# A change to a kernel

A Trainium2 kernel in Tile. Each change is traced through the code before it is run; then its result is given, and at the end why.

## The inputs

From the reference program:

~~~python
D_MODEL = 2048
BATCH = 1
SEQ = 256
DEPTH = 2
MEM_LEN = 256
CHUNK = 64
CONV_K = 4
NORM_EPS = 1e-6
L2_EPS = 1e-6
N_EVEN = (DEPTH + 1) // 2
N_ODD = DEPTH // 2
A_HEADS = 8
A_DK = 128
A_DV = D_MODEL // 2 // A_HEADS
A_QK = A_HEADS * A_DK
A_V = A_HEADS * A_DV
B_HEADS = 8
B_DK = 128
B_DV = D_MODEL // 2 // B_HEADS
B_QK = B_HEADS * B_DK
B_V = B_HEADS * B_DV
HY_SIZES = (A_QK, A_QK, A_V, A_V, B_QK, B_QK, B_V, B_V, B_HEADS, B_HEADS)
HY_PROJ = sum(HY_SIZES)
HY_MIX = A_V + B_V
SSD_DINNER = 2 * D_MODEL
SSD_HEADDIM = 64
SSD_HEADS = SSD_DINNER // SSD_HEADDIM
SSD_GROUPS = 8
SSD_DSTATE = 128
SSD_CONV_DIM = SSD_DINNER + 2 * SSD_GROUPS * SSD_DSTATE
SSD_PROJ = SSD_DINNER + SSD_CONV_DIM + SSD_HEADS
XA_HEADS = 4
XA_HEAD_DIM = 128
XA_DIM = XA_HEADS * XA_HEAD_DIM
D_FF = ((8 * D_MODEL + 3 * 256 - 1) // (3 * 256)) * 256
kernel_name = 'hybrid_hgrn2_gdn_ssd_trunk'
_drawn_inputs = setup_inputs
def setup_inputs(seed: int = 0) -> dict:
    key = jax.random.key(seed)
    ks = jax.random.split(key, 32)
    return {
        'x': _normal(ks[0], (BATCH, SEQ, D_MODEL), 1.0),
        'mem': _normal(ks[1], (BATCH, MEM_LEN, D_MODEL), 1.0),
        'norm_mix': _gain(ks[2], (DEPTH, D_MODEL)),
        'norm_xattn': _gain(ks[3], (DEPTH, D_MODEL)),
        'norm_mem': _gain(ks[4], (DEPTH, D_MODEL)),
        'norm_ffn': _gain(ks[5], (DEPTH, D_MODEL)),
        'norm_final': _gain(ks[6], (D_MODEL,)),
        'hy_w_in': _dense(ks[7], (N_EVEN, D_MODEL, HY_PROJ)),
        'hgrn_lb_logits': _normal(ks[8], (N_EVEN + 1, A_QK), 0.1),
        'hgrn_norm': _gain(ks[9], (N_EVEN, A_V)),
        'gdn_conv_w': _normal(ks[10], (N_EVEN, CONV_K, B_QK + B_QK + B_V), CONV_K ** -0.5),
        'gdn_a_log': _a_log(ks[11], (N_EVEN, B_HEADS)),
        'gdn_dt_bias': _dt_bias(ks[12], (N_EVEN, B_HEADS)),
        'gdn_norm': _gain(ks[13], (N_EVEN, B_V)),
        'hy_w_out': _dense(ks[14], (N_EVEN, HY_MIX, D_MODEL)),
        'ssd_w_in': _dense(ks[15], (N_ODD, D_MODEL, SSD_PROJ)),
        'ssd_conv_w': _normal(ks[16], (N_ODD, CONV_K, SSD_CONV_DIM), CONV_K ** -0.5),
        'ssd_conv_b': _normal(ks[17], (N_ODD, SSD_CONV_DIM), 0.02),
        'ssd_dt_bias': _dt_bias(ks[18], (N_ODD, SSD_HEADS)),
        'ssd_a_log': _a_log(ks[19], (N_ODD, SSD_HEADS)),
        'ssd_d': 1.0 + _normal(ks[20], (N_ODD, SSD_HEADS), 0.1),
        'ssd_norm': _gain(ks[21], (N_ODD, SSD_DINNER)),
        'ssd_w_out': _dense(ks[22], (N_ODD, SSD_DINNER, D_MODEL)),
        'xa_wq': _dense(ks[23], (DEPTH, D_MODEL, XA_DIM)),
        'xa_wk': _dense(ks[24], (DEPTH, D_MODEL, XA_DIM)),
        'xa_wv': _dense(ks[25], (DEPTH, D_MODEL, XA_DIM)),
        'xa_wo': _dense(ks[26], (DEPTH, XA_DIM, D_MODEL)),
        'ffn_w_gate': _dense(ks[27], (DEPTH, D_MODEL, D_FF)),
        'ffn_w_up': _dense(ks[28], (DEPTH, D_MODEL, D_FF)),
        'ffn_w_down': _dense(ks[29], (DEPTH, D_FF, D_MODEL)),
    }
def setup_inputs(seed=0):
    import zlib
    import numpy as np
    out = dict(_drawn_inputs(seed))
    spreads = {}
    factors = {'norm_xattn': 8.0,
     'norm_mem': 8.0,
     'norm_ffn': 2.794,
     'norm_final': 2.785,
     'hgrn_lb_logits': 8.0,
     'hgrn_norm': 5.421,
     'gdn_norm': 5.556,
     'ssd_conv_b': 3.218,
     'ssd_norm': 4.342}
    for name, (base, spread) in spreads.items():
        noise = np.random.default_rng([zlib.crc32(name.encode()), seed]).standard_normal(out[name].shape)
        drawn = base * np.exp(spread * noise) if base else spread * noise
        out[name] = jnp.asarray(drawn.astype(out[name].dtype))
    for name, factor in factors.items():
        out[name] = (out[name] * factor).astype(out[name].dtype)
    return out
~~~

## The kernel

This version passes the check below.

~~~python
from contextlib import ExitStack
import numpy as np
import concourse.bass as bass
import concourse.tile as tile
from concourse import mybir
from concourse._compat import with_exitstack
F32 = mybir.dt.float32
F32R = mybir.dt.float32r
U32 = mybir.dt.uint32
I32 = mybir.dt.int32
AF = mybir.ActivationFunctionType
ALU = mybir.AluOpType
AX = mybir.AxisListType
PSUM = bass.MemoryType.PSUM
P = 128
D = 2048
T = 256
KT = D // P
DFF = 5632
EPS = 1e-6
COLS = {}
_n = 0
for _name, _w in (("norm_mix", 32), ("norm_xattn", 32), ("norm_mem", 32), ("norm_ffn", 32), ("norm_final", 16),
                  ("lb", 16), ("hgrn_norm", 8), ("gdn_conv", 96), ("gdn_norm", 8),
                  ("ssd_conv", 192), ("ssd_conv_b", 48), ("ssd_norm", 32), ("ssd_d", 32),
                  ("gdn_a_log", 8), ("gdn_dt_bias", 8), ("ssd_a_log", 64), ("ssd_dt_bias", 64)):
    COLS[_name] = (_n, _w)
    _n += _w
NCOLS = _n
C_ID, C_GT, C_LE = 0, 128, 256
C_LV = 384
LEVELS = (1, 2, 4, 8, 16, 32, 64)
BLOCKS = {
    "hy_w_in": [(0, KT, n, 512) for n in range(0, 8192, 512)] + [(0, KT, 8080, P)],
    "hy_w_out": [(k, nk, n, 512) for k, nk in ((8, 4), (12, 4), (0, 4), (4, 4)) for n in range(0, D, 512)],
    "ssd_w_in": ([(0, KT, n, 512) for n in range(0, 8192, 512)] + [(0, KT, n, 512) for n in range(8192, 10240, 512)]
                 + [(0, KT, 10176, P)]),
    "ssd_w_out": [(k, KT, n, 512) for k in (0, KT) for n in range(0, D, 512)],
    "xa_wq": [(0, KT, 0, 512)], "xa_wk": [(0, KT, 0, 512)],
    "xa_wv": [(0, KT, 0, 512)],
    "xa_wo": [(0, 4, n, 512) for n in range(0, D, 512)],
    "ffn_w_gate": [(0, KT, n, 512) for n in range(0, DFF, 512)],
    "ffn_w_up": [(0, KT, n, 512) for n in range(0, DFF, 512)],
    "ffn_w_down": ([(k, nk, n, 512) for k, nk in ((0, 16), (16, 16), (32, 12)) for n in range(0, 1536, 512)]
                   + [(0, 16, 1536, 512), (16, 16, 1536, 512)]
                   + [(32, 12, n, 256) for n in (1536, 1792)]),
}
FIRST = {}
for _name, _blocks in BLOCKS.items():
    _t = 0
    for _k, _nk, _c, _w in _blocks:
        FIRST[_name, _k, _c, _w] = _t
        _t += _nk * _w // 1024
BUFS = {"b2": 4, "tmp": 2, "sm": 2}
NCST = C_LV + 128 * len(LEVELS)
def constants():
    a = np.arange(P)[:, None]
    b = np.arange(P)[None, :]
    parts = [a == b, a > b, a <= b]
    for s in LEVELS:
        parts.append(((b // s) % 2 == 1) & (a // s == b // s - 1))
    return np.concatenate([p.astype(np.float32) for p in parts], axis=1)
@with_exitstack
def trunk(ctx: ExitStack, tc: tile.TileContext, A: dict, out: bass.AP):
    nc = tc.nc
    pe, act, dve, pool = nc.tensor, nc.scalar, nc.vector, nc.gpsimd
    cp = ctx.enter_context(tc.tile_pool(name="const", bufs=1))
    wp = ctx.enter_context(tc.tile_pool(name="w", bufs=4))
    up = ctx.enter_context(tc.tile_pool(name="u", bufs=16))
    mp = ctx.enter_context(tc.tile_pool(name="m", bufs=1))
    dp = ctx.enter_context(tc.tile_pool(name="d", bufs=1, space=bass.MemoryType.DRAM))
    pa = ctx.enter_context(tc.tile_pool(name="pa", bufs=4, space=PSUM))
    pt = ctx.enter_context(tc.tile_pool(name="pt", bufs=1, space=PSUM))
    pm = ctx.enter_context(tc.tile_pool(name="pm", bufs=3, space=PSUM))
    cols = cp.tile([P, NCOLS], F32, name="cols")
    nc.scalar.dma_start(cols[:, 0:KT], A["cols"][:, 0:KT])
    warm = cp.tile([P, 1], F32, name="warm")
    pool.memset(warm, 1.0)
    act.activation(warm, warm, AF.Square)
    cst = cp.tile([P, C_LV], F32, name="cst")
    ident = cst[:, C_ID:C_ID + P]
    le = cst[:, C_LE:C_LE + P]
    eps = cp.tile([P, 1], F32, name="eps")
    pool.memset(eps, EPS)
    mr = cp.tile([P, 2, P], F32R, name="mr")
    gt_r, ones_r = mr[:, 0, :], mr[:, 1, :]
    gt, ones = gt_r.bitcast(F32), ones_r.bitcast(F32)
    def later(ins):
        return tc.keep_in_program_order(ins)
    def constants_in():
        later(nc.sync.dma_start(cst, A["cst"][:, 0:C_LV]))
        later(nc.sync.dma_start(cols[:, KT:], A["cols"][:, KT:]))
        dve.tensor_copy(gt_r, cst[:, C_GT:C_GT + P])
        dve.tensor_scalar(ones_r, ident, 0.0, 1.0, op0=ALU.mult, op1=ALU.add)
    def col(name, i=0, n=1):
        o = COLS[name][0] + i
        return cols[:, o:o + n]
    def mm(o, lhsT, rhs, start=True, stop=True):
        return pe.matmul(o, lhsT=lhsT, rhs=rhs, start=start, stop=stop, skip_group_check=True)
    def tt(e, o, a, b, op):
        e.tensor_tensor(o, a, b, op=op)
    def stt(o, a, s, b, op0, op1):
        dve.scalar_tensor_tensor(o, a, s, b, op0=op0, op1=op1)
    def t4(tag, shape, dt=F32):
        return mp.tile(shape, dt, name=tag, tag=tag, bufs=BUFS.get(tag, 1))
    def psb(shape=None):
        return pm.tile(shape or [P, 512], F32, name="mx", tag="mx")
    def log_exp_tables():
        tc.keep_in_program_order(act.preload_act_table_set("natural_log_exp_and_others"))
    def rsqrt(o, x, n, eps=EPS):
        shape = list(o.shape)
        tag = "b2" if shape[-1] > 8 else "sm"
        v, w = t4(tag, shape), t4(tag, shape)
        if isinstance(eps, float):
            dve.tensor_scalar(v, x, 1.0 / n, eps, op0=ALU.mult, op1=ALU.add)
        else:
            stt(v, x, 1.0 / n, eps, ALU.mult, ALU.add)
        dve.tensor_scalar(o.bitcast(I32), v.bitcast(I32), -0.5, float(0x5F3759DF), op0=ALU.mult, op1=ALU.add)
        for _ in range(3):
            tt(dve, w, o, o, ALU.mult)
            stt(w, w, -0.5, v, ALU.mult, ALU.mult)
            stt(o, w, 1.5, o, ALU.add, ALU.mult)
    def split(hi, lo, src):
        act.copy(hi, src)
        tt(dve, lo, src, hi.bitcast(F32), ALU.subtract)
    def wtiles(W, k0, nk, n0, n):
        step = 1024 // n
        name, layer = W
        t = FIRST[name, k0, n0, n]
        for kg in range(0, nk, step):
            raw = wp.tile([P, step, n], F32, name="wr", tag="wr", bufs=4)
            nc.sync.dma_start(raw, A[name][layer, t + kg // step].rearrange("p (k n) -> p k n", n=n))
            wh = wp.tile([P, step, n], F32R, name="wh", tag="wh")
            wl = wp.tile([P, step, n], F32R, name="wl", tag="wl")
            split(wh, wl, raw)
            for kk in range(step):
                yield kg + kk, wh[:, kk, :], wl[:, kk, :]
    def wstat(W, n0, u):
        acc = pa.tile([P, T], F32, name="acc", tag="acc")
        for k, wh, wl in wtiles(W, 0, KT, n0, P):
            xh, xl = u[k // 4][0][:, k % 4, :], u[k // 4][1][:, k % 4, :]
            mm(acc, wh, xh, k == 0, False)
            mm(acc, wh, xl, False, False)
            mm(acc, wl, xh, False, k == KT - 1)
        return acc
    stream = []
    def xstat(W, n0, n, u, *rows):
        accs = [pa.tile([P, n], F32, name="acc", tag="acc") for _ in range(2)]
        rows = rows or ((0, KT),)
        nk = sum(r[1] for r in rows)
        tiles = (t[1:] for r in rows for t in wtiles(W, *r, n0, n))
        for k, (wh, wl) in enumerate(tiles):
            for a in range(2):
                xh = u[k // 4][0][:, k % 4, a * P:(a + 1) * P]
                xl = u[k // 4][1][:, k % 4, a * P:(a + 1) * P]
                mm(accs[a], xh, wh, k == 0, False)
                mm(accs[a], xh, wl, False, False)
                stream.append(mm(accs[a], xl, wh, False, k == nk - 1))
        return accs
    def utiles():
        return (up.tile([P, 4, T], F32R, name="u", tag="u"), up.tile([P, 4, T], F32R, name="u", tag="u"))
    class Lazy(list):
        def __init__(self, make):
            super().__init__()
            self.make = make
        def __getitem__(self, i):
            while len(self) <= i:
                self.make(len(self))
            return super().__getitem__(i)
    class SquareSum:
        def __init__(self):
            self.s = cp.tile([P, T], F32, name="ss", tag="ss", bufs=2)
            self.first = True
        def add(self, src):
            for i in range(2):
                q = t4("b2", [P, 2, T])
                act.activation(q, src[:, 2 * i:2 * i + 2], AF.Square)
                if self.first:
                    tt(dve, self.s, q[:, 0], q[:, 1], ALU.add)
                    self.first = False
                else:
                    tt(dve, q[:, 0], q[:, 0], q[:, 1], ALU.add)
                    tt(dve, self.s, self.s, q[:, 0], ALU.add)
        def column(self, n):
            r = cp.tile([P, 2], F32, name="r", tag="r", bufs=2)
            ps = psb([P, 2])
            for a in range(2):
                mm(ps[:, a:a + 1], self.s[:, a * P:(a + 1) * P], ones[:, 0:1])
            rsqrt(r, ps, n)
            return r
    class Norm:
        def __init__(self, gain, load, r=None):
            self.gain = gain
            self.load = load
            self.u = Lazy(self.block)
            self.ss = None if r else SquareSum()
            self.r = r
        def block(self, nb):
            src = self.load(nb)
            hi, lo = utiles()
            for c in range(4):
                g = col(self.gain[0], self.gain[1] + nb * 4 + c)
                act.activation(hi[:, c], src[:, c], AF.Copy, scale=g)
                stt(lo[:, c], src[:, c], g, hi[:, c].bitcast(F32), ALU.mult, ALU.subtract)
            self.u.append((hi, lo))
            if self.ss:
                self.ss.add(src)
                if nb == 3:
                    self.column()
        def column(self):
            if self.r is None:
                self.r = self.ss.column(D)
            elif callable(self.r):
                self.r = self.r()
            return self.r
    h = [cp.tile([P, 2, 512], F32, name=f"h{nb}") for nb in range(4)]
    def turned(src, i, ps=None):
        if ps is None:
            ps = psb([P, 2, T])
        for x in range(2):
            c = 2 * i + x
            for a in range(2):
                pe.transpose(ps[:, x, a * P:(a + 1) * P], src[a][:, c * P:(c + 1) * P], ident)
        return ps
    class RowNorm:
        def __init__(self, gain):
            self.gain = gain
            self.u = []
            self.ss = cp.tile([P, 2, 4], F32, name="rss", tag="rss", bufs=2)
            self.r = None
        def block(self, nb, src):
            op = utiles()
            hi, lo = op
            for i in range(2):
                ps = turned((src[:, 0], src[:, 1]), i)
                for x in range(2):
                    c = 2 * i + x
                    g = col(self.gain[0], self.gain[1] + nb * 4 + c)
                    act.activation(hi[:, c], ps[:, x], AF.Copy, scale=g)
                    stt(lo[:, c], ps[:, x], g, hi[:, c].bitcast(F32), ALU.mult, ALU.subtract)
            self.u.append(op)
            self.squares(nb, src)
        def squares(self, nb, src):
            for a in range(2):
                act.activation(t4("b2", [P, 512]), src[:, a], AF.Square, accum_out=self.ss[:, a, nb:nb + 1])
        def column(self):
            if self.r is None:
                self.r = cp.tile([P, 2], F32, name="r", tag="r", bufs=2)
                s = t4("sm", [P, 2])
                dve.tensor_reduce(s, self.ss, axis=AX.X, op=ALU.add)
                rsqrt(self.r, s, D)
            return self.r
    def blk(W, nb):
        return W[nb * 512:(nb + 1) * 512, :].rearrange("(k p) t -> p k t", p=P)
    def behind(ins, other):
        tc.add_manual_dep(getattr(ins, "ins", ins), getattr(other, "ins", other).name, mybir.DependencyInfo(
            mybir.DependencyClass.NoSync, mybir.DependencyReason.DATA), reason="order")
    def project(W, u, rows, done=None, parts=None):
        for nb in range(4):
            n = 256 if nb == 3 and (W[0], rows[0][0], nb * 512, 512) not in FIRST else 512
            for c in range(0, 512, n):
                for a, acc in enumerate(xstat(W, nb * 512 + c, n, u, *rows)):
                    hb = h[nb][:, a, c:c + n]
                    tt(dve, hb, hb, acc, ALU.add)
                    if parts:
                        parts(nb, a, c, n)
            if done:
                done(nb)
    def softplus(o, x, shape):
        e = t4("b2", shape)
        w = t4("b2", shape)
        c = t4("b2", shape)
        act.activation(e, x, AF.Abs)
        act.activation(e, e, AF.Exp, scale=-1.0)
        dve.tensor_scalar(w, e, 1.0, None, op0=ALU.add)
        dve.tensor_scalar(c, w, -1.0, None, op0=ALU.add)
        tt(dve, c, e, c, ALU.subtract)
        act.activation(w, w, AF.Ln)
        act.activation(e, w, AF.Exp, scale=-1.0)
        tt(dve, c, c, e, ALU.mult)
        tt(dve, c, c, w, ALU.add)
        stt(o, x, 0.0, c, ALU.max, ALU.add)
    def conv(c, x, w):
        act.activation(c, x, AF.Copy, scale=w[:, 3:4])
        for s in range(1, 4):
            stt(c[:, s:T], x[:, 0:T - s], w[:, 3 - s:4 - s], c[:, s:T], ALU.mult, ALU.add)
    def evict(o, accs, r, func):
        with tc.high_priority():
            for a in range(2):
                act.activation(o[a], accs[a], func, scale=r[:, a:a + 1])
                if func == AF.Sigmoid:
                    stt(o[a], accs[a], r[:, a:a + 1], o[a], ALU.mult, ALU.mult)
    def rows(N, W, n0, func=AF.Copy, first=None):
        accs = xstat(W, n0, 512, N.u)
        if first:
            first()
        r = N.column()
        o = t4("raw", [P, 2, 512])
        o = [o[:, 0], o[:, 1]]
        evict(o, accs, r, func)
        return o
    def columns(N, W, n0, func=AF.Copy, first=None):
        o = rows(N, W, n0, func, first)
        for i in range(2):
            yield i, turned(o, i, pt.tile([P, 2, T], F32, name="tn", tag="tn"))
    def heads_by_token(N, W, n0, c0):
        s = t4("w", [P, T])
        act.copy(s, wstat(W, n0, N.u))
        ps = psb([P, 2, P])
        for a in range(2):
            pe.transpose(ps[:, a], s[:, a * P:(a + 1) * P], ident)
        return ps[:, :, c0:P]
    def decays(gs, h0, pool_e):
        gs, cj = gs
        E = t4(pool_e, [P, 4, 3, P])
        gle = []
        for a in range(2):
            g2 = t4("tmp", [P, 2, 4, P], F32R)
            for q in range(2):
                tt(dve, g2[:, q], gs[q][:, a, h0:h0 + 4].bitcast(F32).unsqueeze(2).to_broadcast([P, 4, P]),
                   le.unsqueeze(1).to_broadcast([P, 4, P]), ALU.mult)
            gle.append(g2)
        p00, p01, p11 = psb([P, 4, P]), psb([P, 4, P]), psb([P, 4, P])
        mm(p00, gt_r, gle[0][:, 0], True, False)
        mm(p00, gt_r, gle[0][:, 1], False, True)
        act.activation(E[:, :, 0, :], p00, AF.Exp)
        mm(p01, ones_r, gle[1][:, 0], True, False)
        mm(p01, ones_r, gle[1][:, 1], False, True)
        for m in range(4):
            act.activation(E[:, m, 1, :], p01[:, m], AF.Exp, bias=cj[:, h0 + m:h0 + m + 1])
        mm(p11, gt_r, gle[1][:, 0], True, False)
        mm(p11, gt_r, gle[1][:, 1], False, True)
        act.activation(E[:, :, 2, :], p11, AF.Exp)
        return E
    def decay_parts(gT, n):
        gh, gl = t4("gh", [P, 2, n], F32R), t4("gl", [P, 2, n], F32R)
        split(gh, gl, gT)
        cj = t4("cj", [P, n])
        ps = psb([P, n])
        mm(ps, gt, gT[:, 0, :])
        dve.tensor_copy(cj, ps)
        return (gh, gl), cj
    def head_norm(o_ps, gate, yT, eps):
        ms = cp.tile([P, 2, 4], F32, name="hms", tag="hms", bufs=1)
        for a in range(2):
            sq = t4("b2", [P, 4, P])
            act.activation(sq, o_ps[a], AF.Square)
            dve.tensor_reduce(ms[:, a], sq, axis=AX.X, op=ALU.add)
        rsqrt(ms, ms, P, eps)
        for a in range(2):
            y = t4("b2", [P, 4, P])
            for m in range(4):
                stt(y[:, m], o_ps[a][:, m], ms[:, a, m:m + 1], gate[:, a, m * P:(m + 1) * P], ALU.mult, ALU.mult)
            for m in range(4):
                pe.transpose(yT[m // 2][:, m % 2, a * P:(a + 1) * P], y[:, m], ident)
    def head_out(yT, norm, g):
        hi, lo = utiles()
        for m in range(4):
            w = col(norm, g * 4 + m)
            ps = yT[m // 2][:, m % 2, :]
            act.activation(hi[:, m, :], ps, AF.Copy, scale=w)
            stt(lo[:, m, :], ps, w, hi[:, m, :].bitcast(F32), ALU.mult, ALU.subtract)
        return hi, lo
    def operand_home():
        o = up.tile([P, 2, 512], F32, name="uf", tag="u")
        pool.memset(o[:, 0, 0:1], 0.0)
        return o
    def gate_rows(N, W, n0, func=AF.Silu, tag="gate", n=512):
        o = t4(tag, [P, 2, 512]) if isinstance(tag, str) else tag
        for c in range(0, 512, n):
            accs = xstat(W, n0 + c, n, N.u)
            evict([o[:, a, c:c + n] for a in range(2)], accs, N.column(), func)
        return o
    def hybrid(N, nxt):
        W = ("hy_w_in", 0)
        lv = t4("big", [P, len(LEVELS) + 1, P])
        mask64 = lv[:, len(LEVELS), :].rearrange("p (a b) -> p a b", a=2)
        pool.memset(mask64, 1.0)
        pool.memset(mask64[:, :, 0:1], 0.0)
        def small_heads():
            ps = heads_by_token(N, W, 8080, 112)
            r = N.column()
            bt, gT = t4("bt", [P, 2, 8]), t4("gT", [P, 2, 8])
            na = cp.tile([P, 8], F32, name="na8")
            act.activation(na, col("gdn_a_log", 0, 8), AF.Exp)
            for a in range(2):
                act.activation(bt[:, a], ps[:, a, 0:8], AF.Sigmoid, scale=r[:, a:a + 1])
                stt(gT[:, a], ps[:, a, 8:16], r[:, a:a + 1], col("gdn_dt_bias", 0, 8), ALU.mult, ALU.add)
            softplus(gT, gT, [P, 2, 8])
            stt(gT, gT, -1.0, na.unsqueeze(1).to_broadcast([P, 2, 8]), ALU.mult, ALU.mult)
            return decay_parts(gT, 8), bt
        def conv_in(j, g, o):
            for i, ps in columns(N, W, 4096 + 1024 * j + 512 * g, first=constants_in if (j, g) == (1, 0) else None):
                for x in range(2):
                    m = 2 * i + x
                    conv(o[:, m, :], ps[:, x], col("gdn_conv", 4 * (8 * j + 4 * g + m), 4))
        d_m, d_x, d_t = [dp.tile([8, P + 1, P], F32, name=f"scratch{i}", tag=f"scratch{i}") for i in range(3)]
        def square(d, a):
            return d[4 * a:4 * a + 4, 0:P, :].rearrange("m j i -> j m i")
        def blocks(d):
            v = d.rearrange("x r c -> x (r c)").rearrange("x (b q) -> x b q", b=8)[:, :, 0:16 * P]
            return v.rearrange("x b (r c) -> x b r c", c=P)[:, :, :, 0:16]
        def levels_in():
            later(nc.sync.dma_start(lv[:, 0:len(LEVELS)], A["cst"][:, C_LV:NCST].rearrange("p (l n) -> p l n", n=P)))
            zero = t4("b2", [P, 4, P])
            pool.memset(zero, 0.0)
            for d in (d_x, d_t):
                for a in range(2):
                    nc.gpsimd.dma_start(square(d, a), zero)
        heads, inverse = [], []
        def gdn(g):
            kq = t4("kq", [P, 4, 2, T])
            nps = psb([P, 2, 2, 4])
            E = None
            for j, dst in ((1, 0), (0, 1)):
                c = kq[:, :, dst, :]
                conv_in(j, g, c)
                if j and not heads:
                    heads.extend(small_heads())
                elif not j:
                    E = decays(heads[0], 4 * g, "D")
                    for b in (0, 2):
                        tt(dve, E[:, :, b, :], E[:, :, b, :], le.unsqueeze(1).to_broadcast([P, 4, P]), ALU.mult)
                act.activation(c, c, AF.Silu)
                sq = t4("tmp", [P, 4, T])
                act.activation(sq, c, AF.Square)
                for a in range(2):
                    for m in range(4):
                        mm(nps[:, dst, a, m:m + 1], sq[:, m, a * P:(a + 1) * P], ones[:, 0:1])
            if g == 0:
                levels_in()
            nv, rk = t4("nv", [P, 2, 2, 4]), t4("rk", [P, 2, 4])
            dve.tensor_scalar(nv, nps, EPS, None, op0=ALU.add)
            rsqrt(rk, nps[:, 0], 1)
            tt(dve, nv[:, 0], nv[:, 0], rk, ALU.mult)
            tt(dve, rk, rk, rk, ALU.mult)
            tt(dve, rk, rk, heads[1][:, :, 4 * g:4 * g + 4], ALU.mult)
            dve.tensor_scalar(nv[:, 1], nv[:, 1], EPS * P, None, op0=ALU.mult)
            c = t4("cv", [P, 4, T])
            conv_in(2, g, c)
            act.activation(c, c, AF.Silu)
            v = t4("vt", [P, 2, 4, P])
            for a in range(2):
                ps = psb([P, 4, P])
                for m in range(4):
                    pe.transpose(ps[:, m], c[:, m, a * P:(a + 1) * P], ident)
                tt(dve, v[:, a], ps, nv[:, 0, a].unsqueeze(2).to_broadcast([P, 4, P]), ALU.mult)
            gate = gate_rows(N, W, 7168 + 512 * g)
            M = t4("MD", [P, 4, 3, P])
            for m in range(4):
                p0 = psb([P, 2, 2, P])
                mm(p0, kq[:, m, 0, 0:P], kq[:, m])
                p1 = psb([P, 2, P])
                mm(p1, kq[:, m, 0, P:T], kq[:, m, :, P:T])
                b0, b1 = rk[:, 0, m:m + 1], rk[:, 1, m:m + 1]
                stt(M[:, m, 0:2], p0[:, 0], b0, E[:, m, 0:2], ALU.mult, ALU.mult)
                stt(M[:, m, 2], p1[:, 0], b1, E[:, m, 2], ALU.mult, ALU.mult)
                stt(E[:, m, 0:2], p0[:, 1], b0, E[:, m, 0:2], ALU.mult, ALU.mult)
                stt(E[:, m, 2], p1[:, 1], b1, E[:, m, 2], ALU.mult, ALU.mult)
            for a in range(2):
                nc.gpsimd.dma_start(square(d_m, a), M[:, :, 2 * a, :])
            U = t4("b2", [64, 16, 16])
            nc.gpsimd.dma_start(U, blocks(d_m))
            x = t4("b2", [64, 2, 16, 16])
            w = t4("b2", [64, 16, 16])
            pool.memset(x, 0.0)
            pool.memset(x[:, 0].rearrange("p a b -> p (a b)")[:, ::17], 1.0)
            for k in range(15):
                n, r = 15 - k, k + 1
                o, e = x[:, 0, 0:r, r:16], w[:, 0:r, r:16]
                tt(dve, e, x[:, 0, 0:r, k:r].to_broadcast([64, r, n]),
                   U[:, k:r, r:16].to_broadcast([64, r, n]), ALU.mult)
                tt(dve, o, o, e, ALU.subtract)
            dve.tensor_copy(x[:, 1].rearrange("p a b -> p b a"), x[:, 0])
            X = t4("X", [P, 2, 4, P])
            XT = t4("XT", [P, 2, 4, P])
            for q, (d, t) in enumerate(((d_x, X), (d_t, XT))):
                nc.gpsimd.dma_start(blocks(d), x[:, q])
                for a in range(2):
                    nc.gpsimd.dma_start(t[:, a], square(d, a))
            for li, s in enumerate(LEVELS):
                if s < 16:
                    continue
                mb = lv[:, li, :].unsqueeze(1).to_broadcast([P, 4, P])
                for a in range(2):
                    B = t4("b2", [P, 4, P])
                    tt(dve, B, M[:, :, 2 * a, :], mb, ALU.mult)
                    ps = psb([P, 4, P])
                    for m in range(4):
                        ins = mm(ps[:, m], B[:, m], XT[:, a, m])
                        if (s, a, m) == (16, 0, 0):
                            inverse.append(ins)
                    R = t4("b2", [P, 4, P])
                    act.copy(R, ps)
                    pX = psb([P, 4, P])
                    for m in range(4):
                        mm(pX[:, m], R[:, m], X[:, a, m])
                    if s < 64:
                        pT = psb([P, 4, P])
                        for m in range(4):
                            mm(pT[:, m], X[:, a, m], R[:, m])
                    tt(dve, X[:, a], X[:, a], pX, ALU.subtract)
                    if s < 64:
                        tt(dve, XT[:, a], XT[:, a], pT, ALU.subtract)
            w = t4("w", [P, 2, 4, P])
            ps = psb([P, 4, P])
            for m in range(4):
                mm(ps[:, m], X[:, 0, m], v[:, 0, m])
            act.copy(w[:, 0], ps)
            ps = psb([P, 4, P])
            for m in range(4):
                mm(ps[:, m], M[:, m, 1], w[:, 0, m])
            tt(dve, v[:, 1], v[:, 1], ps, ALU.subtract)
            ps = psb([P, 4, P])
            for m in range(4):
                mm(ps[:, m], X[:, 1, m], v[:, 1, m])
            act.copy(w[:, 1], ps)
            return finish(g, w, gate, lambda m: E[:, m, 0], lambda m: E[:, m, 1], lambda m: E[:, m, 2], "gdn_norm", nv[:, 1])
        def finish(g, v, gate, S00, S01, S11, norm, eps):
            os = [psb([P, 4, P]) for _ in range(2)]
            for m in range(4):
                mm(os[0][:, m], S00(m), v[:, 0, m])
            for m in range(4):
                mm(os[1][:, m], S01(m), v[:, 0, m], True, False)
                mm(os[1][:, m], S11(m), v[:, 1, m], False, True)
            yT = [psb([P, 2, T]) for _ in range(2)]
            head_norm(os, gate, yT, eps)
            return head_out(yT, norm, g)
        def hgrn(g):
            kq = t4("kq", [P, 2, 4, T])
            lf = t4("tmp", [P, 4, T])
            for i, ps in columns(N, W, 1024 + 512 * g):
                act.activation(lf[:, 2 * i:2 * i + 2], ps, AF.Sigmoid)
                act.activation(kq[:, 0, 2 * i:2 * i + 2], ps, AF.Sigmoid, scale=-1.0)
            for m in range(4):
                dve.tensor_scalar(kq[:, 0, m], kq[:, 0, m], lb[:, 1, 4 * g + m:4 * g + m + 1], None, op0=ALU.mult)
            for i, ps in columns(N, W, 512 * g, AF.Sigmoid):
                act.copy(kq[:, 1, 2 * i:2 * i + 2], ps)
            gate = gate_rows(N, W, 3072 + 512 * g, AF.Sigmoid, "gate" if g else homes[0])
            G = t4("cv", [P, 4, T])
            for m in range(4):
                l0, l1 = lb[:, 0, 4 * g + m:4 * g + m + 1], lb[:, 1, 4 * g + m:4 * g + m + 1]
                act.activation(lf[:, m], lf[:, m], AF.Ln, bias=l0, scale=l1)
                for a in range(2):
                    sl = slice(a * P, (a + 1) * P)
                    dve.tensor_tensor_scan(G[:, m, sl], lv[:, len(LEVELS), :], lf[:, m, sl], 0.0,
                                           op0=ALU.mult, op1=ALU.add)
            k, q = kq[:, 0], kq[:, 1]
            S = t4("D", [P, 12, P])
            for i in range(2):
                ps = psb([P, 4, P])
                for x in range(4):
                    m, a = i * 2 + x // 2, x % 2
                    sl = slice(a * P, (a + 1) * P)
                    mm(ps[:, x], k[:, m, sl], q[:, m, sl])
                tt(dve, S[:, 4 * i:4 * i + 4], ps, ident.unsqueeze(1).to_broadcast([P, 4, P]), ALU.mult)
            for li, s in enumerate(LEVELS):
                nb = 1024 // (2 * s)
                vw = lambda t: t.rearrange("p h (b two s) -> p (h b) two s", two=2, s=s)
                Xl = t4("tmp", [P, 4, T])
                Xv, Gv = vw(Xl), vw(G)
                ref = Gv[:, :, 0, s - 1:s].to_broadcast([P, nb, s])
                tt(dve, Xv[:, :, 0, :], ref, Gv[:, :, 0, :], ALU.subtract)
                if s < 64:
                    tt(dve, Xv[:, :, 1, :], Gv[:, :, 1, :], ref, ALU.subtract)
                    act.activation(Xl, Xl, AF.Exp)
                else:
                    act.activation(Xv[:, :, 0, :], Xv[:, :, 0, :], AF.Exp)
                    act.activation(Xv[:, :, 1, :], Gv[:, :, 1, :], AF.Exp)
                tt(dve, Xv[:, :, 0, :], Xv[:, :, 0, :], vw(k)[:, :, 0, :], ALU.mult)
                tt(dve, Xv[:, :, 1, :], Xv[:, :, 1, :], vw(q)[:, :, 1, :], ALU.mult)
                ps = psb([P, 8, 64])
                for x in range(8):
                    m, a = x // 2, x % 2
                    xa = Xl[:, m, a * P:(a + 1) * P]
                    mm(ps[:, x].rearrange("p (b s) -> p b s", s=s), xa,
                       xa.rearrange("p (b two s) -> p b two s", two=2, s=s)[:, :, 1, :])
                right = lambda t: t.rearrange("p x (b two s) -> p x b two s", two=2, s=s)[:, :, :, 1, :]
                msk = right(lv[:, li, :].unsqueeze(1))
                dve.copy_predicated(right(S[:, 0:8]), msk.to_broadcast([P, 8, 64 // s, s]).bitcast(U32),
                                    ps.rearrange("p x (b s) -> p x b s", s=s))
            Xl = t4("tmp", [P, 4, T])
            G4 = G.rearrange("p h (a two s) -> p h a two s", a=2, two=2)
            tt(dve, G4[:, :, :, 1, :], G4[:, :, :, 1, :], G4[:, :, :, 0, 63:64].to_broadcast([P, 4, 2, 64]), ALU.add)
            tt(dve, Xl[:, :, 0:P], G[:, :, P - 1:P].to_broadcast([P, 4, P]), G[:, :, 0:P], ALU.subtract)
            act.activation(Xl[:, :, 0:P], Xl[:, :, 0:P], AF.Exp)
            act.activation(Xl[:, :, P:T], G[:, :, P:T], AF.Exp)
            tt(dve, Xl[:, :, 0:P], Xl[:, :, 0:P], k[:, :, 0:P], ALU.mult)
            tt(dve, Xl[:, :, P:T], Xl[:, :, P:T], q[:, :, P:T], ALU.mult)
            ps = psb([P, 4, P])
            for m in range(4):
                mm(ps[:, m], Xl[:, m, 0:P], Xl[:, m, P:T])
            act.copy(S[:, 8:12], ps)
            v = gate_rows(N, W, 2048 + 512 * g, AF.Copy, "vt" if g else homes[1]).rearrange("p a (m d) -> p a m d", m=4)
            return finish(g, v, gate, lambda m: S[:, 2 * m], lambda m: S[:, 8 + m], lambda m: S[:, 2 * m + 1],
                          "hgrn_norm", EPS)
        yb = [gdn(0)]
        homes = [operand_home(), operand_home()]
        yb.append(gdn(1))
        lg = col("lb", 0, 16)
        mx = cp.tile([P, 8], F32, name="lbm")
        e2 = cp.tile([P, 2, 8], F32, name="lbe")
        lb = cp.tile([P, 2, 8], F32, name="lbs")
        tt(dve, mx, lg[:, 0:8], lg[:, 8:16], ALU.max)
        tt(dve, e2, lg.rearrange("p (r c) -> p r c", r=2), mx.unsqueeze(1).to_broadcast([P, 2, 8]), ALU.subtract)
        act.activation(e2, e2, AF.Exp)
        tt(dve, mx, e2[:, 0], e2[:, 1], ALU.add)
        dve.reciprocal(mx, mx)
        tt(dve, lb[:, 0], e2[:, 0], mx, ALU.mult)
        dve.tensor_scalar(lb[:, 1], lb[:, 0], -1.0, 1.0, op0=ALU.mult, op1=ALU.add)
        Wo = ("hy_w_out", 0)
        ya = [hgrn(0)]
        at = len(stream)
        project(Wo, yb[:1], ((8, 4),))
        behind(inverse[1], stream[at + 15])
        ya.append(hgrn(1))
        project(Wo, yb[1:] + ya[:1], ((12, 4), (0, 4)))
        keys = memory_keys(0)
        project(Wo, ya[1:], ((4, 4),), lambda nb: nxt.block(nb, h[nb]))
        return keys
    mem_r = []
    def memory_keys(layer):
        def load_mem(nb):
            raw = wp.tile([P, 4, T], F32, name="wr", tag="wr", bufs=4)
            nc.sync.dma_start(raw, blk(A["memT"], nb))
            return raw
        M = Norm(("norm_mem", 16 * layer), load_mem, mem_r[0] if mem_r else None)
        k = t4("X", [P, 4, T])
        for i, ps in columns(M, ("xa_wk", layer), 0):
            act.copy(k[:, 2 * i:2 * i + 2], ps)
        if not mem_r:
            mem_r.append(cp.tile([P, 2], F32, name="mem_r"))
            dve.tensor_copy(mem_r[0], M.column())
        return M, k
    def xattn(layer, N, nxt, keys=None):
        q = t4("cv", [P, 4, T])
        for i, ps in columns(N, ("xa_wq", layer), 0):
            act.copy(q[:, 2 * i:2 * i + 2], ps)
        M, k = keys or memory_keys(layer)
        pT = [t4(tg, [P, 4, T]) for tg in ("D", "MD")]
        pr = t4("kq", [P, 2, 4, T])
        sc = float(P) ** -0.5
        sm = cp.tile([P, 2, 4], F32, name="xsm", tag="xsm")
        mx = cp.tile([P, 2, 4], F32, name="xmx", tag="xmx")
        for a in range(2):
            for i in range(2):
                ps = psb([P, 2, T])
                for x in range(2):
                    m = 2 * i + x
                    mm(ps[:, x], q[:, m, a * P:(a + 1) * P], k[:, m])
                mi = mx[:, a, 2 * i:2 * i + 2]
                dve.tensor_reduce(mi, ps, axis=AX.X, op=ALU.max)
                dve.tensor_scalar(mi, mi, -sc, None, op0=ALU.mult)
                for x in range(2):
                    m = 2 * i + x
                    act.activation(pr[:, a, m], ps[:, x], AF.Exp, bias=mx[:, a, m:m + 1], scale=sc,
                                   accum_out=sm[:, a, m:m + 1])
        for a in range(2):
            dve.reciprocal(sm[:, a], sm[:, a])
            tt(dve, pr[:, a], pr[:, a], sm[:, a].unsqueeze(2).to_broadcast([P, 4, T]), ALU.mult)
            for b in range(2):
                ps = psb([P, 4, P])
                for m in range(4):
                    pe.transpose(ps[:, m], pr[:, a, m, b * P:(b + 1) * P], ident)
                (act.copy if b else dve.tensor_copy)(pT[b][:, :, a * P:(a + 1) * P], ps)
        v = gate_rows(M, ("xa_wv", layer), 0, AF.Copy, "XT")
        hi, lo = utiles()
        for i in range(2):
            ps = psb([P, 2, T])
            for x in range(2):
                m = 2 * i + x
                for b in range(2):
                    mm(ps[:, x], v[:, b, m * P:(m + 1) * P], pT[b][:, m], x == 0 and b == 0, b == 1)
            split(hi[:, 2 * i:2 * i + 2], lo[:, 2 * i:2 * i + 2], ps)
        project(("xa_wo", layer), [(hi, lo)], ((0, 4),), lambda nb: nxt.block(nb, h[nb]))
    def ffn(layer, N, done=None, parts=None):
        b0 = 0
        for nblk in (4, 4, 3):
            hid = []
            late = None
            def turn(sg):
                hi, lo = op = utiles()
                for i in range(2):
                    split(hi[:, 2 * i:2 * i + 2], lo[:, 2 * i:2 * i + 2], turned(sg, i))
                hid.append(op)
            for b in range(b0, b0 + nblk):
                ga = xstat(("ffn_w_gate", layer), 512 * b, 512, N.u)
                r = N.column()
                sg = t4(("gate", "raw", "w")[b % 3], [P, 2, 512])
                sg = (sg[:, 0], sg[:, 1])
                for a in range(2):
                    act.activation(sg[a], ga[a], AF.Silu, scale=r[:, a:a + 1])
                if late:
                    turn(late)
                ua = xstat(("ffn_w_up", layer), 512 * b, 512, N.u)
                for a in range(2):
                    stt(sg[a], ua[a], r[:, a:a + 1], sg[a], ALU.mult, ALU.mult)
                late = sg
            turn(late)
            last = b0 + nblk == 11
            project(("ffn_w_down", layer), hid, ((4 * b0, 4 * nblk),), done if last else None, parts if last else None)
            b0 += nblk
    def ssd(N, nxt):
        W = ("ssd_w_in", 0)
        dt = t4("dt", [P, 2, 64])
        def step_sizes():
            ps = heads_by_token(N, W, 10176, 64)
            r = N.column()
            gT = t4("gT", [P, 2, 64])
            na = t4("na64", [P, 64])
            act.activation(na, col("ssd_a_log", 0, 64), AF.Exp)
            for a in range(2):
                stt(dt[:, a], ps[:, a], r[:, a:a + 1], col("ssd_dt_bias", 0, 64), ALU.mult, ALU.add)
            softplus(dt, dt, [P, 2, 64])
            stt(gT, dt, -1.0, na.unsqueeze(1).to_broadcast([P, 2, 64]), ALU.mult, ALU.mult)
            return decay_parts(gT, 64)
        gs = step_sizes()
        ssa = SquareSum()
        def bc(half):
            t = [t4(tag, [P, 4, T]) for tag in ("vt", "gate")]
            for j in range(2):
                for i, ps in columns(N, W, 8192 + 1024 * j + 512 * half):
                    for x in (2 * i, 2 * i + 1):
                        b = 32 + 8 * j + 4 * half + x
                        conv(t[j][:, x], ps[:, x % 2], col("ssd_conv", 4 * b, 4))
                        act.activation(t[j][:, x], t[j][:, x], AF.Silu, bias=col("ssd_conv_b", b))
            return t
        def group(g, bct):
            Bt, Ct = bct[0][:, g % 4, :], bct[1][:, g % 4, :]
            cb = t4("b2", [P, 3, P])
            p0 = psb([P, 2, P])
            mm(p0, Bt[:, 0:P], Ct)
            p1 = psb([P, P])
            mm(p1, Bt[:, P:T], Ct[:, P:T])
            tt(dve, cb[:, 0], p0[:, 0], le, ALU.mult)
            act.copy(cb[:, 1], p0[:, 1])
            tt(dve, cb[:, 2], p1, le, ALU.mult)
            xc = t4("cv", [P, 4, T])
            for i, px in columns(N, W, 4096 + 512 * g):
                for m in (2 * i, 2 * i + 1):
                    conv(xc[:, m], px[:, m % 2], col("ssd_conv", 4 * (4 * g + m), 4))
                    act.activation(xc[:, m], xc[:, m], AF.Silu, bias=col("ssd_conv_b", 4 * g + m))
            xd = t4("w", [P, 2, 8, 64])
            for a in range(2):
                ps = psb([P, 8, 64])
                for m in range(4):
                    pe.transpose(ps[:, 2 * m:2 * m + 2, :].rearrange("p a b -> p (a b)"),
                                 xc[:, m, a * P:(a + 1) * P], ident)
                tt(dve, xd[:, a], ps, dt[:, a, 8 * g:8 * g + 8].unsqueeze(2).to_broadcast([P, 8, 64]), ALU.mult)
            y = t4("X", [P, 4, T])
            for half in range(2):
                E = decays(gs, 8 * g + 4 * half, ("D", "MD")[half])
                tt(dve, E, E, cb.unsqueeze(1).to_broadcast([P, 4, 3, P]), ALU.mult)
                ps = psb([P, 2, T])
                for m in range(4):
                    hd = 4 * half + m
                    o = ps[64 * (m % 2):64 * (m % 2) + 64, m // 2, :]
                    mm(o, xd[:, 0, hd], E[:, m, 0:2].rearrange("p a b -> p (a b)"), m // 2 == 0, False)
                    mm(o[:, P:T], xd[:, 1, hd], E[:, m, 2], False, True)
                for x in range(2):
                    m = 2 * half + x
                    stt(y[:, m], xc[:, m], col("ssd_d", 4 * g + m), ps[:, x], ALU.mult, ALU.add)
            for i, z in columns(N, W, 512 * g, AF.Silu):
                tt(dve, y[:, 2 * i:2 * i + 2], y[:, 2 * i:2 * i + 2], z, ALU.mult)
            hi, lo = utiles()
            for m in range(4):
                w = col("ssd_norm", 4 * g + m)
                act.activation(hi[:, m], y[:, m], AF.Copy, scale=w)
                stt(lo[:, m], y[:, m], w, hi[:, m].bitcast(F32), ALU.mult, ALU.subtract)
            ssa.add(y)
            return hi, lo
        Wo = ("ssd_w_out", 0)
        ys = []
        bct = bc(0)
        for g in range(4):
            ys.append(group(g, bct))
        kp = t4("kq", [P, 2, 2, 512])
        part = [t4("XT", [P, 2, 512]), t4("big", [P, 2, 512]), kp[:, 0], kp[:, 1]]
        for nb in range(4):
            accs = xstat(Wo, nb * 512, 512, ys)
            for a in range(2):
                act.copy(part[nb][:, a], accs[a])
        ys = []
        bct = bc(1)
        for g in range(4, 8):
            ys.append(group(g, bct))
        r = ssa.column(2 * D)
        for nb in range(4):
            accs = xstat(Wo, nb * 512, 512, ys, (KT, KT))
            for a in range(2):
                p, hb = part[nb][:, a], h[nb][:, a]
                tt(dve, p, p, accs[a], ALU.add)
                stt(hb, p, r[:, a:a + 1], hb, ALU.mult, ALU.add)
            nxt.block(nb, h[nb])
    def load_x(nb):
        raw = t4(("cv", "X", "XT", "MD")[nb], [P, 4, T])
        if nb == 0:
            nc.sync.dma_start(raw[:, 0:2], blk(A["xT"], nb)[:, 0:2])
            nc.scalar.dma_start(raw[:, 2:4], blk(A["xT"], nb)[:, 2:4])
        else:
            nc.sync.dma_start(raw, blk(A["xT"], nb))
        return raw
    def load_h():
        for nb in range(4):
            later(nc.sync.dma_start(h[nb], A["x"][:, nb * 512:(nb + 1) * 512].rearrange("(a p) c -> p a c", p=P)))
    def input_r():
        load_h()
        N = RowNorm(None)
        for nb in range(4):
            N.squares(nb, h[nb])
        return N.column()
    N0 = Norm(("norm_mix", 0), load_x, input_r)
    N0.u[0]
    N1 = RowNorm(("norm_xattn", 0))
    keys = hybrid(N0, N1)
    N2 = RowNorm(("norm_ffn", 0))
    xattn(0, N1, N2, keys)
    N3 = RowNorm(("norm_mix", 16))
    ffn(0, N2, lambda nb: N3.block(nb, h[nb]))
    N4 = RowNorm(("norm_xattn", 16))
    ssd(N3, N4)
    N5 = RowNorm(("norm_ffn", 16))
    xattn(1, N4, N5)
    gain = [t4(tg, [P, 2, 512]) for tg in ("XT", "vt")]
    for i in range(2):
        later(nc.sync.dma_start(gain[i], A["gain"][:, i * 1024:(i + 1) * 1024].rearrange("p (b c) -> p b c", b=2)))
    fs = cp.tile([P, 2, 4], F32, name="rss", tag="rss", bufs=2)
    fl = t4("sm", [P, 2])
    def final(nb, a, c, n):
        hb = h[nb][:, a, c:c + n]
        if nb == 2 and a == 0:
            log_exp_tables()
        act.activation(t4("b2", [P, n]), hb, AF.Square,
                       accum_out=fl[:, a:a + 1] if c else fs[:, a, nb:nb + 1])
        tt(dve, hb, hb, gain[nb // 2][:, nb % 2, c:c + n], ALU.mult)
    ffn(1, N5, None, final)
    r = cp.tile([P, 2], F32, name="r", tag="r", bufs=2)
    dve.tensor_reduce(r, fs, axis=AX.X, op=ALU.add)
    tt(dve, r, r, fl, ALU.add)
    act.activation(r, r, AF.Ln, bias=eps, scale=1.0 / D)
    act.activation(r, r, AF.Exp, scale=-0.5)
    for nb in range(4):
        for a in range(2):
            hb = h[nb][:, a]
            if (nb, a) in ((0, 1), (2, 0), (3, 0)):
                act.activation(hb, hb, AF.Copy, scale=r[:, a:a + 1])
            else:
                dve.tensor_scalar(hb, hb, r[:, a:a + 1], None, op0=ALU.mult)
        nc.sync.dma_start(out[:, nb * 512:(nb + 1) * 512].rearrange("(a p) c -> p a c", p=P), h[nb])
def layout(inputs):
    f = {k: np.asarray(v) for k, v in inputs.items()}
    def c(a):
        return a.reshape(-1, P).T
    def row(a):
        return np.broadcast_to(a.reshape(1, -1), (P, a.size))
    def cw(a):
        k, n = a.shape
        return a.reshape(k, n // P, P).transpose(2, 1, 0).reshape(P, -1)
    def tiles(w):
        k, n = w.shape
        return w.reshape(-1, 1024 // n, P, n).transpose(0, 2, 1, 3).reshape(-1, P, 1024)
    parts = {
        "norm_mix": c(f["norm_mix"]), "norm_xattn": c(f["norm_xattn"]), "norm_mem": c(f["norm_mem"]),
        "norm_ffn": c(f["norm_ffn"]),
        "norm_final": c(f["norm_final"]), "lb": c(f["hgrn_lb_logits"]), "hgrn_norm": c(f["hgrn_norm"][0]),
        "gdn_conv": cw(f["gdn_conv_w"][0]), "gdn_norm": c(f["gdn_norm"][0]), "ssd_conv": cw(f["ssd_conv_w"][0]),
        "ssd_conv_b": c(f["ssd_conv_b"][0]), "ssd_norm": c(f["ssd_norm"][0]),
        "ssd_d": c(np.repeat(f["ssd_d"][0], 64)),
        "gdn_a_log": row(f["gdn_a_log"]), "gdn_dt_bias": row(f["gdn_dt_bias"]),
        "ssd_a_log": row(f["ssd_a_log"]), "ssd_dt_bias": row(f["ssd_dt_bias"]),
    }
    cols = np.concatenate([parts[n] for n in COLS], axis=1)
    arrays = {"xT": f["x"][0].T, "x": f["x"][0], "memT": f["mem"][0].T, "cols": cols, "cst": constants(),
              "gain": np.broadcast_to(f["norm_final"], (P, D))}
    for n, blocks in BLOCKS.items():
        arrays[n] = np.stack([np.concatenate([tiles(w[P * k:P * (k + nk), c:c + m]) for k, nk, c, m in blocks])
                              for w in f[n]])
    return {n: np.ascontiguousarray(a) for n, a in arrays.items()}
def kernel(**inputs):
    import concourse.bacc as bacc
    from concourse.bass_utils import run_bass_kernel_spmd
    arrays = layout(inputs)
    nc = bacc.Bacc("TRN2", target_bir_lowering=False, num_devices=1)
    A = {n: nc.dram_tensor(f"in_{n}", a.shape, mybir.dt.from_np(a.dtype), kind="ExternalInput").ap()
         for n, a in arrays.items()}
    out = nc.dram_tensor("out", (T, D), F32, kind="ExternalOutput").ap()
    with tile.TileContext(nc, schedule_with_timeline_sim=True) as tc:
        trunk(tc, A, out)
    r = run_bass_kernel_spmd(nc, [{f"in_{n}": a for n, a in arrays.items()}], core_ids=[0])
    return np.ascontiguousarray(r.results[0]["out"]).reshape(1, T, D)
~~~

## The check

Each version is built for the chip and then run in the instruction-level simulator with its race detector on. The run must end, and the outputs must be finite and agree with the reference within bounds. A version can fail by a data race, a semaphore race, a deadlock, NaN or inf, wrong values, a read of memory that it has not written, or a refusal by the build. The simulator fills memory that was never written with NaN and refuses most reads of bytes that still belong to an earlier tile. Tile gives a tile its slot at its first write; tiles of one tag take their slots in the order in which the code first writes them, while other ready work may be reordered; a deadlock over slots is found when the kernel is built.

## Change 1, to the kernel above

~~~diff
--- before.py
+++ after.py
@@ -340,6 +340,7 @@
         mm(ps, gt, gT[:, 0, :])
         dve.tensor_copy(cj, ps)
         return (gh, gl), cj
+    turns = []
     def head_norm(o_ps, gate, yT, eps):
         ms = cp.tile([P, 2, 4], F32, name="hms", tag="hms", bufs=1)
         for a in range(2):
@@ -352,7 +353,9 @@
             for m in range(4):
                 stt(y[:, m], o_ps[a][:, m], ms[:, a, m:m + 1], gate[:, a, m * P:(m + 1) * P], ALU.mult, ALU.mult)
             for m in range(4):
-                pe.transpose(yT[m // 2][:, m % 2, a * P:(a + 1) * P], y[:, m], ident)
+                ins = pe.transpose(yT[m // 2][:, m % 2, a * P:(a + 1) * P], y[:, m], ident)
+                if (a, m) == (0, 0):
+                    turns.append(ins)
     def head_out(yT, norm, g):
         hi, lo = utiles()
         for m in range(4):
@@ -596,7 +599,9 @@
                           "hgrn_norm", EPS)
         yb = [gdn(0)]
         homes = [operand_home(), operand_home()]
+        at = len(stream)
         yb.append(gdn(1))
+        behind(inverse[0], stream[at + 42])
         lg = col("lb", 0, 16)
         mx = cp.tile([P, 8], F32, name="lbm")
         e2 = cp.tile([P, 2, 8], F32, name="lbe")
@@ -615,7 +620,9 @@
         behind(inverse[1], stream[at + 15])
         ya.append(hgrn(1))
         project(Wo, yb[1:] + ya[:1], ((12, 4), (0, 4)))
+        at = len(stream)
         keys = memory_keys(0)
+        behind(turns[-1], stream[at + 7])
         project(Wo, ya[1:], ((4, 4),), lambda nb: nxt.block(nb, h[nb]))
         return keys
     mem_r = []
~~~

### Trace

1. Hunks in order.
 - `turns = []` is added beside `head_norm`. It is a Python list and touches no memory.
 - In `head_norm`, the transpose for (a, m) == (0, 0) is kept. It writes `yT[0][:, 0, 0:P]`, a PSUM tile of tag "mx".
 - In `hybrid`, `at = len(stream)` is taken before `gdn(1)`, then `behind(inverse[0], stream[at + 42])`. This adds one PE-to-PE ordering edge.
 - Around `memory_keys(0)`, `at` is taken again, then `behind(turns[-1], stream[at + 7])`. This is a second such edge.
 - No tile, shape, semaphore or operand changes.

2. Indices. `xstat` appends one entry per (k, a), so 32 per call with KT = 16.
 - `gdn(1)` calls it for j=1, j=0, j=2 and the gate, 128 entries in all. Entry 42 is the second call (j=0), offset 10: k=5, a=0.
 - `memory_keys(0)` calls it once through `columns` and `rows`. Entry 7 is k=3, a=1.
 - Both indices exist. `at` is reassigned before each use, and the old `behind(inverse[1], stream[at + 15])` still has its own `at` after `hgrn(0)`.

3. `behind` uses `getattr(ins, "ins", ins)`. What `pe.transpose` returns is not printed; `mm` returns the result of `pe.matmul`, and that is used in the same way. The verdict does not rest on this point.

4. First edge: can k=5 of `gdn(1)`'s second projection run before `gdn(0)`'s level-16 matmul?
 - It and the matmuls before it in its projection read `N.u[0]` and `N.u[1]`, both made during `gdn(0)`, and weight tiles "wr", "wh", "wl". The latter rotate over 4 slots and are released by matmuls.
 - Its two "acc" slots of 4 are those of `gdn(0)`'s gate; the first projection of `gdn(1)` holds the other two.
 - The gate's accumulators are released by `evict` into "gate", first used there, with `r` from `N.column()`, which `gdn(0)` already had. Nothing in that comes after `inverse[0]`.

5. Does the first projection of `gdn(1)` get stuck on the way?
 - Its accumulators go to "raw", whose previous holder is the j=2 conv of `gdn(0)`. That is turned into "tn" and read by `conv` into "cv", all ahead of the inverse.
 - Conv output into "kq" needs the old kq. Its readers are `mm(p0, kq[:, m, 0, 0:P], kq[:, m])` and the p1 matmul, both ahead of the level loop.
 - "mx" and "b2" tiles that follow the held inverse in tag order are not needed by entry 42. The first edge closes without a cycle.

6. Second edge: what is `turns[-1]`? Calls of `head_norm` so far come from `gdn(0)`, `gdn(1)`, `hgrn(0)` and `hgrn(1)`, in that order through `finish`. So the last entry is the first transpose of `head_norm` in `hgrn(1)`. It must now be placed after k=3, a=1 of the `xa_wk` projection.

7. What does that matmul need? `xl = u[k // 4][1][:, k % 4, ...]` with k=3 takes block 0 of M. `Lazy` calls `block(0)`, which does `hi, lo = utiles()`: two tiles of tag "u". These are first written by `act.activation(hi[:, c], src[:, c], ...)` and the `stt` into lo.

8. What precedes those two tiles in tag "u"? Written in code before `memory_keys(0)` is `hgrn(1)`, whose `finish` ends in `head_out`, also calling `hi, lo = utiles()`.
 - The projects between take no "u" tile.
 - The order over the tag is: N0's 8, `gdn(0)`'s 2, homes 2, `gdn(1)`'s 2, `hgrn(0)`'s 2, `hgrn(1)`'s 2, then M's block 0.
 - Those before M's total 18 against 16 slots, so `hgrn(1)`'s pair already reuses slots.

9. Can `hgrn(1)`'s hi be first written before `turns[-1]`? Its first write for m=0 is `act.activation(hi[:, m, :], ps, AF.Copy, scale=w)` with `ps = yT[0][:, 0, :]`. `turns[-1]` writes columns 0:P of exactly that row. This is read-after-write, so it cannot.

10. The chain closes: `turns[-1]` waits for `stream[at + 7]`; that reads M's block 0; its first write comes after the first write of `hgrn(1)`'s hi and lo, since tiles of one tag are first written in code order; that write reads what `turns[-1]` produces. Free slots would not help, because the order itself holds M's tiles back.

11. Remaining hazards: both edges join instructions on PE only, and no access is added. No race, shape or space question arises, and values would be unchanged if a schedule existed.

12. Forecast: the first edge is sound. The second makes a cycle through tag "u" between `head_out` of `hgrn(1)` and block 0 of the memory norm, on every schedule. The build should find a deadlock over slots.

Verdict before the run: it deadlocks (chance of passing: 9 in 100).

### Result

The version deadlocked.

~~~text
DeadlockException: Deadlock detected!
Tile wh_4646 (needed by I-4648, InstTensorCopy from kernel.py::124) is waiting for a slot of tag 'wh' (without tag= or offset=, a tile's tag is its name) of pool 'w' (bufs=4); all of that tag's slots are held by wh_4535, wh_4572, wh_4590, wh_4628.
Tile wr_4682 (needed by I-4683, InstDMACopy from kernel.py::132) is waiting for a slot of tag 'wr' (without tag= or offset=, a tile's tag is its name) of pool 'w' (bufs=4); all of that tag's slots are held by wr_4539, wr_4594, wr_4644, wr_4650.
If the tiles on a line above must be live at the same time, raise bufs= for their tag or give some of them another tag.
  line 894, in kernel: with tile.TileContext(nc, schedule_with_timeline_sim=True) as tc:
~~~

## Trying a fix

Steps 7 to 10 found it: wh_4535 and wr_4539 are likely the first xa_wk weights and M's block 0 input, held for "u" tiles ordered after `hgrn(1)`'s; wh_4646 and wr_4682 queue behind. The hold needs a matmul independent of M, like the preceding project's last.

~~~diff
--- before.py
+++ after.py
@@ -623,5 +623,5 @@
         at = len(stream)
         keys = memory_keys(0)
-        behind(turns[-1], stream[at + 7])
+        behind(turns[-1], stream[at - 1])
         project(Wo, ya[1:], ((4, 4),), lambda nb: nxt.block(nb, h[nb]))
         return keys
~~~

With `at` taken after the project, `stream[at - 1]` is its last matmul. It reads only `gdn(1)` and `hgrn(0)` operands, takes no "u" or "mx" tile, and its weights precede those of `memory_keys`, so the cycle is gone. The tiles of `hgrn(1)` stay live longer, but nothing in that project needs their slots. The remaining risk is a hazard in the new schedule that the deadlock hid; a pass is likely. Chance of passing: 88 in 100.

The patched version passed the check.

The pass confirms that a matmul before `memory_keys(0)` can hold the transpose; the patched version was not run on a chip. The patch cures the fault for the check, and both edges remain. It gives up the hold behind the `xa_wk` projection. An early first write for the "u" pair of `hgrn(1)`, as `operand_home` gives its tiles, may be another place to mend. That the tiles of `hgrn(1)` stay live longer was not measured.

## Why change 1 failed

The rule that decides is in the check text: tiles of one tag are first written in code order. An edge that holds an instruction behind a later one is therefore unsound when the later one needs a tile whose tag has an earlier tile with a first write that is the held instruction or depends on it. Before the change, no edge tied the transpose to later work, so it could run once its own inputs were ready.

On a chip. The build stops while the instructions are being ordered, so no program exists and nothing reaches a chip.

The trace in hindsight. The forecast was right, and steps 8 to 10 decided it. The indices recount correctly: 42 − 32 = 10, so k=5, a=0; entry 7 is k=3, a=1.

Step 4 is false in "both made during `gdn(0)`": block 0 is made by `N0.u[0]` before `hybrid` is called. It also lists "wr" among the tiles that the matmul reads and that matmuls release, but only `split` reads the raw weights. Step 5 leaves out the Silu and Square activations, which also read the old `kq`, ahead of the level loop. The conclusions do not change.

Step 3's doubt is settled: the patched version still hands the result of `pe.transpose` to `behind`, and it passed. It also keeps the first edge, which bears out the conclusion of steps 4 and 5. The trace did not predict that the message would name the weight tags and not "u"; that the stall begins at "u" is read from the code.

To carry over. When an ordering edge holds an instruction behind work from a later stage, list the tiles that the instruction waited for needs, and check that no earlier tile of the same tag has a first write that is the held instruction or depends on it, and that no slot they need stays taken until after it. The tag that the deadlock message names may be only where the stall piles up.
